# A change to a kernel

A Trainium2 kernel in raw Bass. Each change is traced through the code before it is run; then its result is given, and at the end why.

## The inputs

From the reference program:

~~~python
D_MODEL = 1024
BATCH = 1
SEQ = 256
DEPTH = 2
CHUNK = 64
Q_BLOCK = 128
NORM_EPS = 1e-6
NEG_INF = -1e30
N_EVEN = (DEPTH + 1) // 2
N_ODD = DEPTH // 2
RWKV_HEAD_DIM = 64
RWKV_WIDTH = D_MODEL // 2
RWKV_HEADS = RWKV_WIDTH // RWKV_HEAD_DIM
DECAY_LORA = 64
ICLR_LORA = 64
GATE_LORA = 160
RWKV_GN_EPS = 1e-5 * RWKV_HEAD_DIM
RWKV_SPLITS = (RWKV_WIDTH, 2 * RWKV_WIDTH, 3 * RWKV_WIDTH,
               3 * RWKV_WIDTH + DECAY_LORA, 3 * RWKV_WIDTH + DECAY_LORA + ICLR_LORA)
RWKV_COLS = 3 * RWKV_WIDTH + DECAY_LORA + ICLR_LORA + GATE_LORA
S5_WIDTH = D_MODEL - RWKV_WIDTH
S5_GROUP = 16
S5_GROUPS = S5_WIDTH // S5_GROUP
S5_STATE = 64
S5_DT_MIN = 1e-3
S5_DT_MAX = 1e-1
IN_COLS = RWKV_COLS + S5_WIDTH
MIX_WIDTH = RWKV_WIDTH + S5_WIDTH
DIFF_HEAD_DIM = 64
DIFF_V_DIM = 2 * DIFF_HEAD_DIM
DIFF_HEADS = D_MODEL // DIFF_V_DIM
DIFF_WIDTH = DIFF_HEADS * DIFF_V_DIM
MEM_LEN = 256
MEM_HEADS = 4
MEM_HEAD_DIM = D_MODEL // MEM_HEADS
D_FF = 2816
N_EXPERTS = 8
TOP_K = 2
def setup_inputs(seed=0):
    out = dict(first_inputs(seed))
    for name, value in second_inputs(seed + 1).items():
        if name != "x":
            out[name + "_2"] = value
    return out
def setup_inputs(seed=0):
    import zlib
    import numpy as np
    out = dict(_drawn_inputs(seed))
    spreads = {}
    factors = {'norm_xattn': 4.277,
     'norm_mem': 3.4,
     'xa_q_gain': 3.645,
     'xa_k_gain': 3.684,
     'rw_k_k': 7.463,
     's5_lam_re': 200.0,
     's5_b_glu': 2.719,
     'da_lam_q1': 25.817,
     'q_norm_2': 3.664,
     'conv_b_2': 5.832,
     'da_q_gain': 4.366,
     'da_k_gain': 4.727,
     'da_lam_k2': 4.632,
     'da_sub_gain': 4.121,
     'moe_b_router': 16.68}
    for name, (base, spread) in spreads.items():
        noise = np.random.default_rng([zlib.crc32(name.encode()), seed]).standard_normal(out[name].shape)
        drawn = base * np.exp(spread * noise) if base else spread * noise
        out[name] = jnp.asarray(drawn.astype(out[name].dtype))
    for name, factor in factors.items():
        out[name] = (out[name] * factor).astype(out[name].dtype)
    return out
~~~

## The kernel

This version passes the check below. Parts that the changes do not touch are left out, as marked.

~~~python
from contextlib import ExitStack
import numpy as np
import concourse.bass as bass
from concourse import mybir
F32 = mybir.dt.float32
F32R = mybir.dt.float32r
ALU = mybir.AluOpType
ACT = mybir.ActivationFunctionType
AX_X = mybir.AxisListType.X
P = 128
T = 256
TT = T // P
D = 1024
DT = D // P
# ... lines 15 to 20 left out
N_EXPERTS = 8
# ... lines 22 to 25 left out
SPLITS = 3
# ... lines 27 to 47 left out
    c["slots"] = np.tile(np.arange(T, dtype=f), (P, 1))
# ... lines 49 to 52 left out
    rows = [strict, upto, folded, -upto]
    half = np.arange(64)
# ... lines 55 to 58 left out
    rows.append(np.tile(np.eye(64, dtype=f), (2, 1)))
    c["chunk_masks"] = np.concatenate(rows, 1)
    half = 16
# ... lines 62 to 80 left out
        self.sem, self.base, self.total = sem, 0, 0
    def tick(self, n=1):
        self.total += n
        return n
    def at(self, n):
        return self.base + n
class Chunk:
    def __init__(self, slot, use, src, dst, pos):
        self.slot, self.use, self.src, self.dst, self.pos = slot, use, src, dst, pos
        self.release = None
def build(nc, ins, out, stop):
    with ExitStack() as ctx:
# ... lines 93 to 95 left out
        def sig(name):
            if name not in signals:
                signals[name] = Signal(ctx.enter_context(nc.semaphore(name)))
            return signals[name]
# ... lines 100 to 105 left out
        ident = sb("ident", P)
        ones = sb("ones", P)
# ... lines 108 to 112 left out
        both = ctx.enter_context(nc.psum_tensor("bank01", [P, 2, 512], F32))
        bank = [both[:, 0], both[:, 1]]
# ... lines 115 to 119 left out
        def take(*shape):
            n = int(np.prod(shape))
            v = scratch[:, used[0]:used[0] + n]
            used[0] += n
            assert used[0] <= SCRATCH, used[0]
            names = " ".join(f"a{k}" for k in range(len(shape)))
            if len(shape) == 1:
                return v
            return v.rearrange(f"p ({names}) -> p {names}", **{f"a{k}": shape[k] for k in range(len(shape))})
# ... lines 129 to 138 left out
        tiles_done = sig("tiles_done")
        landed = [sig(f"landed{i}") for i in range(RING)]
        phases = [0]
        block = ctx.enter_context(nc.Block())
# ... lines 143 to 147 left out
                def _(eng):
                    eng.drain().then_inc(fence.sem, 1)
                    eng.wait_ge(fence.sem, n)
# ... lines 151 to 177 left out
        def need(pe, c):
            pe.wait_ge(landed[c.slot].sem, 16 * (c.use + 1))
# ... lines 180 to 182 left out
            return pe.matmul(dst, l[1], r[0], start=False, stop=last_, skip_group_check=True)
        def ordered(eng, s, ins_):
# ... lines 185 to 190 stand in the diff
        def vec(name, src, n, w=P, rep=1):
            COLS[name] = at[0]
            for q in range(rep):
                loads.append((at[0], n, q * w, w, src))
# ... lines 195 to 220 left out
        at[0] = 2 * P
# ... lines 222 to 226 left out
        for a, n, off, w, src in loads:
# ... lines 228 to 238 left out
        NORM_AT = OP_AT - 5 * T - 8
# ... lines 240 to 245 left out
        x_col = scratch[:, NORM_AT + 2 * T:NORM_AT + 2 * T + 8]
        x_sum = scratch[:, NORM_AT + 2 * T + 8:NORM_AT + 3 * T + 8]
        x_sq = scratch[:, NORM_AT + 3 * T + 8:NORM_AT + 5 * T + 8].rearrange("p (a b) -> p a b", a=2)
        def rebase():
            for s in signals.values():
                s.base = s.total
        class Weights:
# ... lines 253 to 287 left out
            def need(self, pe, n):
                pe.wait_ge(self.rest.sem, n + 1)
        weights = Weights()
        evicted = sig("tiles_evicted")
        tile_no = [0]
        flow = {}
        x_hi, x_lo, x_squared, x_gathered = sig("x_hi"), sig("x_lo"), sig("x_squared"), sig("x_gathered")
        x_summed, x_rooted, h_new = sig("x_summed"), sig("x_rooted"), sig("h_new")
        def next_bank(pe):
            n = tile_no[0]
            tile_no[0] += 1
            if n >= 4:
                pe.wait_ge(evicted.sem, n - 3)
            return bank[n % 4]
        def tile3(pe, c, a, x, ready=None):
# ... lines 303 to 313 left out
        def wide_rows(pe, c, half, banks, x, between=None):
# ... lines 315 to 318 left out
            for t in range(TT):
# ... lines 320 to 324 left out
                if half or t:
                    mm.then_inc(tiles_done.sem, tiles_done.tick())
                    marks.append(tiles_done.total)
                if t == 0 and between is not None:
                    between(pe)
            weights.done[c] = tiles_done.total
            return marks
# ... lines 332 to 342 stand in the diff
                    pool.tensor_tensor(x_sum, x_sum, x_sq[:, n % 2], ALU.add).then_inc(x_gathered.sem, x_gathered.tick())
        def carry_hi(act, n, gain, plain, parts=x_parts):
            act.activation(x_plain[:, n] if plain else parts[:, 0, n], h[:, n], ACT.Copy, scale=gain(n))\
               .then_inc(x_hi.sem, x_hi.tick())
        def carry_square(act, n):
            if n >= 3:
                act.wait_ge(x_gathered.sem, x_gathered.at(n - 2))
            act.activation(x_sq[:, n % 2] if n else x_sum, h[:, n], ACT.Square).then_inc(x_squared.sem, x_squared.tick())
        def carry_lo(dve, n, gain, plain, parts=x_parts):
            if not plain:
                dve.wait_ge(x_hi.sem, x_hi.at(n + 1))
                dve.scalar_tensor_tensor(out=parts[:, 1, n], in0=h[:, n], scalar=gain(n),
                                         in1=parts[:, 0, n].bitcast(F32), op0=ALU.mult, op1=ALU.subtract)\
                   .then_inc(x_lo.sem, x_lo.tick())
        def sum_x(pe, full=True, rows=False):
            pe.wait_ge(x_gathered.sem, flow["gathered"])
            if full:
                mm = pe.matmul(bank[7][:, 0:T], ones[:], x_sum, start=True, stop=True)
            for t in range(TT if rows else 0):
                mm = pe.matmul(bank[7][:, T + 2 * t:T + 2 * t + 2], x_sum[:, t * P:(t + 1) * P], ones[:, 0:2], start=True,
                               stop=True)
            mm.then_inc(x_summed.sem, x_summed.tick())
        def root_x(act, full=True, rows=False, load=False):
            if load:
                act.preload_act_table_set(LN_EXP)
            act.wait_ge(x_summed.sem, x_summed.at(1))
# ... lines 369 to 380 left out
        def out_share(pe, c0, n, b, ks, ready):
            w, a = weights.view(c0 + n // 2), n % 2 * P
            for k in ks:
                pe.wait_ge(*ready(k))
                mm = three(pe, b[:, 0:T], [v[:, k, a:a + P] for v in w], [o_parts[:, i, k] for i in range(2)], k == 0, k == DT - 1)
            if ks[-1] == DT - 1:
# ... lines 387 to 393 stand in the diff
                first = begun[0]
            @block.tensor
            def _(pe):
                if begun:
                    banks = [begun[1]] + [next_bank(pe) for _ in range(3)]
                    weights.need(pe, c0 + 1)
                    out_share(pe, c0, 0, banks[0], (EARLY,), ready)
# ... lines 401 to 409 left out
            def _(dve):
                for n in range(DT):
                    dve.wait_ge(tiles_done.sem, marks[n])
                    dve.tensor_tensor(h[:, n], bank[(first + n) % 4][:, 0:T], h[:, n], ALU.add)\
                       .then_inc(evicted.sem, evicted.tick())
# ... lines 415 to 421 left out
            def _(act):
                for n in range(DT):
                    act.wait_ge(evicted.sem, first + n + 1)
                    carry_hi(act, n, gain, plain)
                    carry_square(act, n)
                    if n == 0 and early is not None:
# ... lines 428 to 434 stand in the diff
                for b in range(4):
                    dve.wait_ge(tiles_done.sem, made[b])
                    dve.tensor_tensor(h[:, 2 * b:2 * b + 2], banks[b][:, :].rearrange("p (a b) -> p a b", a=2),
                                      h[:, 2 * b:2 * b + 2], ALU.add).then_inc(h_new.sem, h_new.tick())
                    if b < 3 and used_up[b] is not None:
                        weights.lower(dve, used_up[b])
                    for q in range(2):
                        carry_lo(dve, 2 * b + q, gain, False)
                weights.lower(dve, used_up[3])
            @block.scalar
            def _(act):
                for b in range(4):
                    if b < 3 and used_up[b] is not None:
                        weights.upper(act, used_up[b])
                    act.wait_ge(h_new.sem, h_new.at(b + 1))
                    for q in range(2):
                        carry_hi(act, 2 * b + q, gain, False)
                    for q in range(2):
                        carry_square(act, 2 * b + q)
                weights.upper(act, used_up[3])
            gather_squares()
        def setup():
# ... lines 457 to 460 left out
            tables = take(5, P)
# ... lines 462 to 464 left out
            consts_in, rows_in, memory_in = sig("consts_in"), sig("rows_in"), sig("memory_in")
            vectors_in, late_in = sig("vectors_in"), sig("late_vectors_in")
            early, late = [c for c in pieces if c[0] < 2 * P], [c for c in pieces if c[0] >= 2 * P]
            turned, moved, cleared = sig("turned"), sig("moved"), sig("cleared")
            @block.gpsimd
            def _(pool):
                pool.memset(tables, 0.0).then_inc(cleared.sem, cleared.tick())
                pool.memset(ones[:], 1.0).then_inc(cleared.sem, cleared.tick())
                for c, v in ((EPS_COL, EPS), (ZERO_COL, 0.0), (GN_COL, 1e-5 * 64), (RS_COL, 9 * LN2), (ONE_COL, 1.0)):
                    pool.memset(misc[:, c:c + 1], v).then_inc(cleared.sem, cleared.tick())
            @block.sync
            def _(sp):
                sp.wait_ge(cleared.sem, cleared.at(1))
                for a, n, off, w, src in early:
                    sp.dma_start(tables[a % P:a % P + n, a // P, off:off + w], src)\
                      .then_inc(vectors_in.sem, vectors_in.tick(16))
# ... lines 481 to 535 left out
            def _(dve):
                for i, dst in enumerate((h, memn)):
                    for m in range(DT):
                        n = i * DT + m
                        dve.wait_ge(turned.sem, turned.at(n + 1))
                        dve.tensor_copy(dst[:, m], bank[n % 4][:, 0:T]).then_inc(dve_own.sem, dve_own.tick())
                for n in range(5):
                    dve.wait_ge(turned.sem, turned.at(2 * DT + n + 1))
                    dve.tensor_copy(col[:, n * P:(n + 1) * P], bank[(4 + n) % 8][:, 0:P])
# ... lines 545 to 548 left out
        EARLY = 5
        def attend(items, last, on=None, meanwhile=None):
# ... lines 551 to 556 left out
            if on is not None:
                o_sq, o_log, o_root = x_sq, x_log, x_root
            scored, soft_in, raised, weighed = sig("scored"), sig("soft_in"), sig("raised"), sig("weighed")
            turned, moved, mixed, stored = sig("turned"), sig("moved"), sig("mixed"), sig("out_copied")
            o_squared, o_summed, o_rooted, o_normed = (sig(n) for n in ("squared", "summed", "rooted", "normed"))
            o_hi, o_lo = sig("parts_hi"), sig("parts_lo")
            N = len(items)
            tail = 0 if on is None else 6
            tiles_before = tile_no[0]
            def head(i, lag):
                hd, odd = divmod(i - lag, 2)
                return hd if on is not None and not odd and 0 <= hd < N // 2 else None
# ... lines 569 to 571 left out
            def _(pe):
                for i in range(N + 3 + tail):
# ... lines 574 to 587 left out
                    if 2 <= i < N + 2:
# ... lines 589 to 595 left out
                        mm.then_inc(turned.sem, turned.tick())
                    if 3 <= i < N + 3:
# ... lines 598 to 600 left out
                        if j >= 2:
                            pe.wait_ge(stored.sem, stored.at(j - 1))
                        base, rows, vals, _ = items[j]["out"]
                        for m, val in enumerate(vals):
                            for kt in range(kts):
                                mm = pe.matmul(bank[6 + j % 2][base:base + rows, m * P:(m + 1) * P], val(kt),
                                               pt[:, j % 3, kt], start=kt == 0, stop=kt == kts - 1)
# ... lines 608 to 618 stand in the diff
                    if i < N:
                        nk = items[i]["nk"]
# ... lines 621 to 645 left out
                    if 4 <= i < N + 4:
                        j = i - 4
                        base, rows, vals, dst = items[j]["out"]
# ... lines 649 to 668 left out
            def _(act):
                for i in range(N + 2 + tail):
                    if i < N:
                        nk = items[i]["nk"]
                        for c in range(C):
                            act.wait_ge(soft_in.sem, soft_in.at(C * i + c + 1))
                            if i >= 4:
                                act.wait_ge(turned.sem, turned.at(i - 3))
# ... lines 677 to 679 left out
                    if 2 <= i < N + 2:
                        j = i - 2
                        nk = items[j]["nk"]
                        act.wait_ge(turned.sem, turned.at(j + 1))
                        if j >= 3:
                            act.wait_ge(mixed.sem, mixed.at(j - 2))
# ... lines 686 to 699 stand in the diff
                        ordered(act, act_own, act.activation(o_log, bank[3][:, 0:T], ACT.Ln, scale=1.0 / P,
                                                             bias=misc[:, EPS_COL:EPS_COL + 1]))
# ... lines 702 to 704 left out
            return (stored.sem, stored.base) if on is None else (o_lo.sem, o_lo.base)
        def cross_attention(l, plan_, memory=None):
            rebase()
# ... lines 708 to 714 left out
            if memory:
                buckets, table, future, vec_ = take(384), take(6), take(384), take(384)
                consts_in, boarded = sig("consts_in"), sig("bias_boarded")
# ... lines 718 to 723 left out
            heads = [[2 * i, 2 * i + 1] for i in range(4)]
            G = 4 if memory else 8
            N = 2 * G + (0 if memory else 4)
            first, marks = tile_no[0], []
            squared, summed, rooted, normed = sig("squared"), sig("summed"), sig("rooted"), sig("normed")
            m_hi, m_lo, cleared = sig("parts_hi"), sig("parts_lo"), sig("cleared")
# ... lines 730 to 734 left out
            def gain(n):
                return colv("xa_q_gain" if n < 8 else "xa_k_gain", 1, 2 * l + n % 2)
            @block.gpsimd
            def _(pool):
                pool.memset(no_bias, 0.0).then_inc(cleared.sem, cleared.tick())
# ... lines 740 to 856 left out
        def up_and_down(xp, acts, c0, free, ready, after=None, wide=False, begin=None, emptied=None,
                        by_token=None):
# ... lines 859 to 993 left out
            def _(pool):
                for i in range(0, FT, 2):
                    for j in (i, i + 1):
                        pool.wait_ge(gated.sem, gated.at(j + 1))
                        if j >= 2:
                            pool.wait_ge(multiplied.sem, multiplied.at(j - 1))
                        pool.tensor_tensor(sgr[:, j % 2], sg[:, j % 2], x_root, ALU.mult)\
                            .then_inc(widened.sem, widened.tick())
                    for j in (i, i + 1):
                        rest_of_act(pool, j, prod, acts)
# ... lines 1004 to 1025 left out
        def load_const(dst, name, where=None):
            s_ = sig("consts_in")
            @block.scalar
            def _(act):
                act.dma_start(dst, ins[name]).then_inc(s_.sem, s_.tick(16))
        def diff_mixer(plan_):
# ... lines 1032 to 1038 left out
            lam_ready, summed_lam, consts_in = sig("lam_ready"), sig("summed_lam"), sig("consts_in")
            squared, summed, rooted, normed = sig("squared"), sig("summed"), sig("rooted"), sig("normed")
            cleared = sig("cleared")
            load_const(distance, "c_distance")
            ready, first, marks = x_ready(), tile_no[0], []
            N, LAM_AT = 2 * DT + 4, 4
            @block.gpsimd
            def _(pool):
                pool.memset(kz, 0.0).then_inc(cleared.sem, cleared.tick())
                pool.wait_ge(consts_in.sem, consts_in.at(16))
                for hd in range(DT):
                    pool.tensor_scalar(bias[:, hd], distance, -8.0 * 2.0 ** (-8.0 * (hd + 1) / DT), None, ALU.mult)\
                        .then_inc(cleared.sem, cleared.tick())
# ... lines 1052 to 1106 left out
            def _(dve):
# ... lines 1108 to 1128 left out
                for n in range(N):
# ... lines 1130 to 1142 left out
                    i_.then_inc(evicted.sem, evicted.tick())
# ... lines 1144 to 1152 left out
                dve.wait_ge(cleared.sem, cleared.at(1 + DT))
            items = []
            for hd in range(DT):
                for qt in range(TT):
                    qs, nk = slice(qt * P, (qt + 1) * P), (qt + 1) * P
                    items.append({
                        "nk": nk, "scale": 0.125, "ready": (normed.sem, normed.at(DT)),
                        "comps": [([(q[:, hd, qs], kz[:, hd, c, 0:nk])], bias[:, hd, T - nk:T]) for c in range(2)],
# ... lines 1161 to 1172 stand in the diff
        def together3(pe, specs, x, ready, between=None):
            banks = [next_bank(pe) for _ in specs]
            for c in sorted({c for c, _ in specs}):
                weights.need(pe, c)
            marks = []
            for k in range(DT):
                if k == DT - 1 and between is not None:
# ... lines 1180 to 1189 left out
        def enter(gain, first_chunk):
            arrived, carried = sig("moe_h_back"), x_lo.total - DT
            rebase()
            @block.scalar
            def _(act):
                for n in range(DT):
                    act.wait_ge(arrived.sem, n // 2 + 1)
                    carry_hi(act, n, gain, False)
                    carry_square(act, n)
                weights.upper(act, first_chunk + 2)
            @block.vector
            def _(dve):
                weights.lower(dve, first_chunk + 2)
# ... lines 1203 to 1232 left out
        def down_sums(made, y, upper=None, lower=None, load=True):
# ... lines 1234 to 1250 left out
            def _(dve):
                for b in range(3):
                    if b:
                        dve.wait_ge(x_squared.sem, x_squared.at(b + 1))
                        if b > 1:
                            dve.wait_ge(x_gathered.sem, x_gathered.at(b - 1))
                        dve.tensor_tensor(pairs[0], pairs[0], pairs[b], ALU.add)\
                           .then_inc(x_gathered.sem, x_gathered.tick())
# ... lines 1259 to 1261 left out
            def _(pe):
                pe.wait_ge(x_gathered.sem, x_gathered.at(2))
                for q in range(2):
                    pe.matmul(sums, ones[:], y[:, q], start=q == 0, stop=False)
                pe.wait_ge(x_squared.sem, x_squared.at(4))
# ... lines 1267 to 1272 stand in the diff
            def _(dve):
                dve.wait_ge(x_rooted.sem, root)
                for n in range(DT + 2):
                    if n < DT:
                        dve.scalar_tensor_tensor(out=y[:, n], in0=src(n) if src else y[:, n], scalar=post(n), in1=x_root, op0=ALU.mult,
                                                 op1=ALU.mult).then_inc(scaled.sem, scaled.tick())
                    m = 0 if n == 0 else n - 1
                    if n != 1 and m < DT:
                        dve.wait_ge(scaled.sem, scaled.at(m + 1))
# ... lines 1282 to 1294 left out
            def _(dve):
                weights.lower(dve, left)
            @block.scalar
            def _(act):
                for n in range(DT):
                    act.wait_ge(added.sem, added.at(n + 1))
                    carry_hi(act, n, gain, False)
                    carry_square(act, n)
                weights.upper(act, left)
# ... lines 1304 to 1310 left out
            def _(dve):
                weights.lower(dve, left + 1)
                weights.lower(dve, left + 2)
            @block.scalar
            def _(act):
                for n in range(DT):
                    act.wait_ge(added.sem, added.at(n + 1))
                    carry_hi(act, n, gain, False, x_first)
                    carry_square(act, n)
                weights.upper(act, left + 1)
                weights.upper(act, left + 2)
# ... lines 1322 to 1340 left out
        def hybrid(l, plan_, wide):
# ... lines 1342 to 1354 left out
            o_rows = take(TT, D)
# ... lines 1356 to 1365 left out
            consts_in, cleared = sig("consts_in"), sig("cleared")
# ... lines 1367 to 1369 left out
            def _(act):
                act.dma_start(row_f, ins["b_f_2"][l:l + 1].to_broadcast([P, 6])).then_inc(consts_in.sem, consts_in.tick(16))
# ... lines 1372 to 1381 left out
            c_, f_, a_ = plan_["c"], plan_["f"], plan_["a"]
# ... lines 1383 to 1393 left out
            base = evicted.total
# ... lines 1395 to 1397 left out
            def _(pool):
                pool.wait_ge(evicted.sem, base + place["kr", 0] + 1)
                pool.memset(spread, 0.0).then_inc(cleared.sem, cleared.tick())
# ... lines 1401 to 1585 left out
            for m in range(DT):
                for qt in range(TT):
                    qs, nk = slice(qt * P, (qt + 1) * P), (qt + 1) * P
                    heads = []
# ... lines 1590 to 1599 left out
            stored = attend_rows(pairs, used_up[order[-1]] + SPLITS, o_rows, (normed.sem, normed.at(4)), first_out)
            release(0)
            return lambda k_: (stored[0], stored[1] + k_ + 1)
        def attend_rows(pairs, last, o_rows, ready, begin):
# ... lines 1604 to 1607 left out
            turned, moved, mixed, stored, inverted = sig("turned"), sig("moved"), sig("mixed"), sig("out_copied"), sig("inverted")
            o_turned, o_hi, o_lo = sig("o_turned"), sig("parts_hi"), sig("parts_lo")
            N, t0 = len(pairs), tile_no[0]
            def o_bank(m):
                return bank[(t0 + (3 if m < DT - 1 else 1)) % 4]
# ... lines 1613 to 1615 left out
            def weighed(n):
                return bank[6 + n % 2][:, 0:130].rearrange("p (q c) -> p q c", q=2)
# ... lines 1618 to 1623 stand in the diff
                for n in range(N + 7):
                    if n < 3:
                        pe.wait_ge(evicted.sem, t0 - 2 if n < 2 else t0)
                    if n < N:
                        if n >= 3:
                            pe.wait_ge(soft_in.sem, soft_in.at(2 * n - 4))
# ... lines 1630 to 1635 stand in the diff
                        pe.wait_ge(raised.sem, raised.at(2 * j + 2))
                        if j >= 2:
                            pe.wait_ge(moved.sem, moved.at(j - 1))
                        for q in range(2):
                            for kt in range(kts):
                                i = q * kts + kt
                                mm = pe.transpose(bank[4 + j % 2][:, i * P:(i + 1) * P], p[:, j % 3, q, kt * P:(kt + 1) * P],
                                                  ident[:])
                        mm.then_inc(turned.sem, turned.tick())
                    if 3 <= n < N + 3:
# ... lines 1646 to 1648 left out
                        if j >= 2:
                            pe.wait_ge(stored.sem, stored.at(j - 1))
                        for q, (_, _, _, val) in enumerate(pairs[j][2]):
                            for kt in range(kts):
                                mm = pe.matmul(weighed(j)[:, q], pt[:, j % 2, q * kts + kt], val[:, kt], start=kt == 0,
                                               stop=kt == kts - 1)
                        mm.then_inc(mixed.sem, mixed.tick())
# ... lines 1656 to 1670 stand in the diff
                    dve.wait_ge(o_hi.sem, o_hi.at(m + 1))
                    dve.tensor_tensor(o_parts[:, 1, m], o_bank(m)[:, 0:T], o_parts[:, 0, m].bitcast(F32), ALU.subtract)\
                       .then_inc(o_lo.sem, o_lo.tick())
# ... lines 1674 to 1726 left out
        def conv_ffn(l, plan_, gain, x_first):
# ... lines 1728 to 1738 left out
            scaled, normed = sig("y_scaled"), sig("normed")
# ... lines 1740 to 1745 left out
            def free(pe, n):
# ... lines 1747 to 1761 left out
                                       "ready": lambda k: (x_lo.sem, x_lo.at(k + 1))},
# ... lines 1763 to 1853 left out
            def _(pool):
                for i in range(FT):
                    rest_of_act(pool, i, prod, acts)
# ... lines 1857 to 1889 left out
            def _(pool):
                for t in range(TT):
                    pool.wait_ge(squared.sem, squared.at(2 * t + 1))
                    pool.tensor_scalar(eps[:, t:t + 1], sums[:, 2 * t:2 * t + 1], EPS, None, ALU.add)\
                        .then_inc(based.sem, based.tick())
# ... lines 1895 to 1917 left out
            def _(act):
                store(act, 2)
                act.wait_ge(stored.sem, stored.at(64))
# ... lines 1921 to 2118 left out
            def _(pool):
                pool.memset(wide, 0.0).then_inc(zeroed.sem, zeroed.tick())
                pool.memset(ct[:, 0:2], 0.0).then_inc(zeroed.sem, zeroed.tick())
                for t in range(DT):
                    pool.wait_ge(k_rooted.sem, k_rooted.at(t // 4 + 1))
                    pool.tensor_tensor(k0[:, t], k0[:, t], krs[:, t // 2], ALU.mult).then_inc(k_normed.sem, k_normed.tick())
# ... lines 2125 to 2205 left out
                def o(i_):
                    ordered(dve, dve_own, i_)
# ... lines 2208 to 2317 left out
        def rwkv(y, v0, mixed, late, plan_):
            kept, room, zone, (r, k, v, lo), lw, om, w = mixed
            memg, v_last = late
            H, CH = 8, T // P
# ... lines 2322 to 2336 left out
            def _(pool):
                pool.memset(resets, 1.0).then_inc(reset_in.sem, reset_in.tick())
                pool.wait_ge(reset_in.sem, reset_in.at(1))
                pool.memset(resets.rearrange("p j (c t) -> p j c t", c=CH)[:, :, :, 0:1], 0.0)\
                    .then_inc(reset_in.sem, reset_in.tick())
# ... lines 2342 to 2465 left out
                def o(i_):
                    ordered(dve, dve_own, i_)
# ... lines 2468 to 2740 left out
            def _(dve):
                def o(i_):
                    ordered(dve, dve_own, i_)
# ... lines 2744 to 2774 left out
                for n in range(LV * NG + 1):
# ... lines 2776 to 2781 left out
                    if n >= 1:
                        k_ = n - 1
# ... lines 2784 to 2900 left out
        def moe(c0, o_ready, gain, gain_next):
            release(0)
            E = N_EXPERTS
            mark, xt_at = used[0], used[0]
            xt_parts = [take_parts("xt_hi", TT, D),
# ... lines 2906 to 2912 stand in the diff
            count, crowd = take(E), take(E)
# ... lines 2914 to 2945 stand in the diff
                pe.matmul(bank[7][:, E:TT * E], ones[:], pick[:, 0], start=False, stop=True, skip_group_check=True)\
                  .then_inc(placed.sem, placed.tick())
                for t in range(TT):
                    mm = pe.matmul(bank[6][:, 0:E], ones[:], pick[:, t], start=t == 0, stop=t == TT - 1)
                mm.then_inc(placed.sem, placed.tick())
            @block.scalar
# ... lines 2952 to 2962 stand in the diff
                def o(i_):
                    ordered(dve, dve_own, i_)
                def wide(v_):
# ... lines 2966 to 2989 stand in the diff
                o(dve.tensor_tensor(gates, one, wide(top[:, 5]), ALU.mult))
                o(dve.tensor_tensor(two, two, wide(top[:, 6]), ALU.mult))
                o(dve.tensor_tensor(gates, gates, two, ALU.add))
                rows_root = x_col[:, 0:4].rearrange("p (t two) -> p t two", two=2)[:, :, 0:1]
                o(dve.tensor_tensor(scaled_gates, gates, rows_root.to_broadcast([P, TT, E]), ALU.mult))
                for q in range(2):
                    dve.tensor_copy(choice[:, :, q, 1:2], rows_root)
                dve.wait_ge(placed.sem, placed.at(1))
                dve.tensor_copy(place, bank[7][:, 0:TT * E].rearrange("p (t e) -> p t e", t=TT))\
                   .then_inc(counted.sem, counted.tick())
# ... lines 3000 to 3045 left out
            gathered, fetched, tokens_lo, gate_in, gate_out, done = (
# ... lines 3047 to 3384 left out
            def dve_fast(dve):
# ... lines 3386 to 3438 left out
                for half in range(2):
                    wait(dve, y_out, E - 1, half + 1)
                    c_ = slice(half * 512, (half + 1) * 512)
                    dve.tensor_tensor(ye_parts[:, 1, c_], bank[4 + half][:, :], ye_parts[:, 0, c_].bitcast(F32), ALU.subtract)\
                       .then_inc(y_last.sem, 1)
                for b in range(4):
                    add_back(E, b, bank[(6, 7, 4, 5)[b]][:, :], b - 3, h_back)
# ... lines 3446 to 3448 left out
                for n in (DT - 2, DT - 1):
# ... lines 3450 to 3455 stand in the diff
                gather(pe, 1, FREE)
                pair_wait(pe, fetched, 0, 1)
                shares(pe, FIRST_HI[0])
                pe.wait_ge(crowd_known.sem, crowd_known.at(1))
# ... lines 3460 to 3467 left out
            def _(act):
                act.wait_ge(turned.sem, turned.at(4))
# ... lines 3470 to 3472 left out
                act.wait_ge(crowd_known.sem, crowd_known.at(1))
# ... lines 3474 to 3483 left out
            def _(dve):
                dve.wait_ge(counted.sem, counted.at(1))
                make_slots(dve, 0)
                dve.wait_ge(counted.sem, counted.at(2))
# ... lines 3488 to 3497 stand in the diff
                with dve.If(many == 0):
                    dve_fast(dve)
                with dve.Else():
                    dve.wait_ge(weights_hi.sem, weights_hi.base + 2)
                    pair_wait(dve, gathered, 0, 9)
                    with dve.Fori(0, E) as e:
# ... lines 3504 to 3525 left out
        ready = cross_attention(0, {"q": p_["q0"]}, (k0, v0))
        out_and_carry(p_["o0"], ready, lambda n: colv("norm_ffn", 1, n))
        swiglu(p_, lambda n: colv("norm_mix", 1, DT + n))
        begun, ready = diff_mixer(p_)
        out_and_carry(p_["da_o"], ready, lambda n: colv("norm_xattn", 1, DT + n), begun=begun)
        ready = cross_attention(1, {"q": p_["q1"], "k": p_["kv1"], "v": p_["kv1"] + 4})
        plans = moe(p_["o1"], ready, lambda n: colv("norm_ffn", 1, DT + n), lambda n: colv("ln_mix_pre_2", 1, n))
        enter(lambda n: colv("ln_mix_pre_2", 1, n), plans[0]["c"])
        for l, p_ in enumerate(plans):
# ... lines 3535 to 3542 left out
            gain = lambda n, l=l: colv("ln_ffn_pre_2", 1, l * DT + n)
# ... lines 3544 to 3582 left out
~~~

## The check

Each version is built for the chip and then run in the instruction-level simulator with its race detector on. The run must end, and the outputs must be finite and agree with the reference within bounds. A version can fail by a data race, a semaphore race, a deadlock, NaN or inf, wrong values, a read of memory that it has not written, or a refusal by the build. The simulator fills memory that was never written with NaN and refuses most reads of bytes that still belong to an earlier tile.

## Change 1, to the kernel above

~~~diff
--- before.py
+++ after.py
@@ -185,6 +185,9 @@
             ins_.then_inc(s.sem, s.tick())
             eng.wait_ge(s.sem, s.total)
         act_own, dve_own = sig("act_own"), sig("dve_own")
+        def stay_on(pe, b, count):
+            for _ in range(count):
+                pe.matmul(bank[b][:, 0:P], ones[:], ones[:], start=True, stop=True)
         COLS = {}
         loads = []
         at = [0]
@@ -332,11 +335,11 @@
         def x_ready():
             base = flow["x_lo"]
             return lambda k: (x_lo.sem, base + k + 1)
-        def gather_squares():
-            flow["x_hi"], flow["x_lo"], flow["gathered"] = x_hi.base, x_lo.base, x_gathered.base + DT - 1
+        def gather_squares(count=DT):
+            flow["x_hi"], flow["x_lo"], flow["gathered"] = x_hi.base, x_lo.base, x_gathered.base + count - 1
             @block.gpsimd
             def _(pool):
-                for n in range(1, DT):
+                for n in range(1, count):
                     pool.wait_ge(x_squared.sem, x_squared.at(n + 1))
                     if n > 1:
                         pool.wait_ge(x_gathered.sem, x_gathered.at(n - 1))
@@ -387,7 +390,7 @@
                 mm.then_inc(tiles_done.sem, tiles_done.tick())
                 weights.done[c0 + n // 2] = tiles_done.total
                 return tiles_done.total
-        def out_and_carry(c0, ready, gain, plain=False, early=None, begun=None):
+        def out_and_carry(c0, ready, gain, plain=False, early=None, begun=None, last_square=True):
             rebase()
             marks, first = [], tile_no[0]
             if begun:
@@ -428,7 +431,7 @@
                         early(act)
                     if n % 2:
                         weights.upper(act, c0 + n // 2 + SPLITS)
-            gather_squares()
+            gather_squares(DT if last_square else DT - 1)
         def pairs_and_carry(made, banks, gain, used_up):
             @block.vector
             def _(dve):
@@ -608,11 +611,11 @@
                         mm.then_inc(mixed.sem, mixed.tick())
                     hd = head(i, 7)
                     if hd is not None:
-                        if hd == N // 2 - 1:
-                            meanwhile(pe, (o_lo.sem, o_lo.base))
                         pe.wait_ge(o_squared.sem, o_squared.at(hd + 1))
                         pe.matmul(bank[3][:, 0:T], ones[:], o_sq[:, hd % 2], start=True, stop=True)\
                           .then_inc(o_summed.sem, o_summed.tick())
+                        if hd >= N // 2 - 2:
+                            meanwhile(pe, (o_lo.sem, o_lo.base), range(EARLY - 1) if hd < N // 2 - 1 else (EARLY - 1,))
             @block.vector
             def _(dve):
                 for i in range(N + 4 + tail):
@@ -686,14 +689,14 @@
                         act.activation(pt[:, j % 3, 0:nk // P],
                                        bank[4 + j % 2][:, 0:nk].rearrange("p (a b) -> p a b", b=P),
                                        ACT.Copy).then_inc(moved.sem, moved.tick())
+                    hd = head(i, 6)
+                    if hd is not None:
+                        act.wait_ge(stored.sem, stored.at(2 * hd + 2))
+                        act.activation(o_sq[:, hd % 2], on[:, hd % 4], ACT.Square).then_inc(o_squared.sem, o_squared.tick())
                     hd = head(i, 8)
                     if hd is not None:
                         act.wait_ge(o_normed.sem, o_normed.at(hd + 1))
                         act.activation(o_parts[:, 0, hd], on[:, hd % 4], ACT.Copy).then_inc(o_hi.sem, o_hi.tick())
-                    hd = head(i, 6)
-                    if hd is not None:
-                        act.wait_ge(stored.sem, stored.at(2 * hd + 2))
-                        act.activation(o_sq[:, hd % 2], on[:, hd % 4], ACT.Square).then_inc(o_squared.sem, o_squared.tick())
                     hd = head(i, 7)
                     if hd is not None:
                         act.wait_ge(o_summed.sem, o_summed.at(hd + 1))
@@ -1161,12 +1164,13 @@
                         "out": (0, P, [lambda kt_, m=hd: v[:, kt_, m * P:(m + 1) * P]], on[:, hd % 4:hd % 4 + 1, qs])})
             release(XP_AT)
             begun = []
-            def first_heads(pe, o_done):
+            def first_heads(pe, o_done, heads):
                 c0 = plan_["da_o"]
-                begun.append(tile_no[0])
-                begun.append(next_bank(pe))
-                weights.need(pe, c0)
-                out_share(pe, c0, 0, begun[1], range(EARLY), lambda k_: (o_done[0], o_done[1] + k_ + 1))
+                if not begun:
+                    begun.append(tile_no[0])
+                    begun.append(next_bank(pe))
+                    weights.need(pe, c0)
+                out_share(pe, c0, 0, begun[1], heads, lambda k_: (o_done[0], o_done[1] + k_ + 1))
             stored = attend(items, chunk_of(N - 1) + SPLITS, on, first_heads)
             release(0)
             return begun, lambda k_: (stored[0], stored[1] + k_ + 1)
@@ -1267,6 +1271,7 @@
                 for q in range(2):
                     mm = pe.matmul(sums, ones[:], y[:, 6 + q], start=False, stop=q == 1)
                 mm.then_inc(x_summed.sem, x_summed.tick())
+                stay_on(pe, (tile_no[0] + 1) % 4, 13)
         def add_y(y, root, post, after, src=None):
             added, scaled = sig("h_added"), sig("y_scaled")
             @block.vector
@@ -1618,6 +1623,13 @@
             def whole(n, lag):
                 m = n - lag
                 return m // 2 if m % 2 == 0 and 0 <= m // 2 < DT else None
+            def turn_o(pe, m):
+                pe.wait_ge(stored.sem, stored.at(2 * m + 2))
+                if 0 < m < DT - 1:
+                    pe.wait_ge(o_lo.sem, o_lo.at(m))
+                for t in range(TT):
+                    mm = pe.transpose(o_bank(m)[:, t * P:(t + 1) * P], o_rows[:, t, m * P:(m + 1) * P], ident[:])
+                mm.then_inc(o_turned.sem, o_turned.tick())
             @block.tensor
             def _(pe):
                 pe.wait_ge(*ready)
@@ -1630,6 +1642,9 @@
                         for q, ((l, r), _, _, _) in enumerate(pairs[n][2]):
                             mm = pe.matmul(scores(n, q), l, r, start=True, stop=True)
                         mm.then_inc(scored.sem, scored.tick())
+                    m = whole(n, 6)
+                    if m is not None and m < DT - 2:
+                        turn_o(pe, m)
                     if 2 <= n < N + 2:
                         j = n - 2
                         kts = pairs[j][1] + 1
@@ -1656,15 +1671,10 @@
                         if j == N - 2:
                             begin(pe, range(1), (o_lo.sem, o_lo.base))
                     m = whole(n, 5)
-                    if m is not None:
+                    if m is not None and m >= DT - 2:
                         if m == DT - 1:
                             begin(pe, range(1, 3), (o_lo.sem, o_lo.base))
-                        pe.wait_ge(stored.sem, stored.at(2 * m + 2))
-                        if 0 < m < DT - 1:
-                            pe.wait_ge(o_lo.sem, o_lo.at(m))
-                        for t in range(TT):
-                            mm = pe.transpose(o_bank(m)[:, t * P:(t + 1) * P], o_rows[:, t, m * P:(m + 1) * P], ident[:])
-                        mm.then_inc(o_turned.sem, o_turned.tick())
+                        turn_o(pe, m)
                 begin(pe, range(3, DT - 1), (o_lo.sem, o_lo.base))
             def rest_of_o(dve, m):
                 if m is not None:
@@ -2906,7 +2916,7 @@
                         nc.alloc_sbuf_tensor_at("xt_lo", [P, TT, D], F32R, offset=memn_at)]
             minus = take_parts("minus", P)
             slots, before = take(T), take(P)
-            wr, lg, row_b = take(DT, E), take(TT, E), take(E)
+            lg, row_b = take(TT, E), take(E)
             eq, one, two, two_l = (take(TT, E) for _ in range(4))
             pick, gates, place, scaled_gates = (take(TT, E) for _ in range(4))
             choice, share = take(TT, 2, 2), take(2, 2)
@@ -2914,32 +2924,60 @@
             top = take(8, TT)
             routing = used[0]
             x, row_l = x_plain, take(E)
+            wr, by_expert, pick_expert, restart = take(DT, 32), take(T), take(E), take(TT, E)
             assert used[0] <= NORM_AT
-            consts_in = sig("consts_in")
+            consts_in, cleared, gathered_rows = sig("consts_in"), sig("cleared"), sig("rows_in")
             def tables(act):
-                for dst, name in ((wr, "router_view"), (row_b[0:1], "moe_b_router"), (before, "c_before"), (slots, "c_slots")):
+                act.wait_ge(cleared.sem, cleared.total)
+                for dst, name in ((wr[:, :, 0:E], "router_view"), (row_b[0:1], "moe_b_router"), (before, "c_before"), (slots, "c_slots")):
                     act.dma_start(dst, ins[name]).then_inc(consts_in.sem, consts_in.tick(16))
-            out_and_carry(c0, o_ready, gain, True, tables)
+            def router(pe, ks):
+                for k in ks:
+                    mm = pe.matmul(bank[4][32 * (k % 4):32 * (k % 4) + 32, 0:T], wr[:, k], x[:, k], start=k < 4, stop=k >= 4,
+                                   tile_position=(0, 32 * (k % 4)))
+                return mm
+            rebase()
+            @block.gpsimd
+            def _(pool):
+                pool.wait_ge(evicted.sem, tile_no[0] + 1)
+                pool.memset(wr, 0.0).then_inc(cleared.sem, cleared.tick())
+            out_and_carry(c0, o_ready, gain, True, tables, last_square=False)
+            all_squares, free = x_squared.total, tile_no[0]
+            turned, copied, routed, chosen, placed = (sig(n) for n in ("turned", "copied", "routed", "chosen", "placed"))
+            rested, crowd_known, counted = sig("scaled"), sig("moe_crowd"), sig("moe_counted")
             arrived = flow["x_hi"]
             rebase()
-            turned, copied, routed, chosen, placed = (sig(n) for n in ("turned", "copied", "routed", "chosen", "placed"))
-            rested, crowd_known, counted = sig("scaled"), sig("moe_crowd"), sig("moe_counted")
             @block.tensor
             def _(pe):
+                def turns(n):
+                    half, t = divmod(n, 2)
+                    for m in range(4):
+                        mm = pe.transpose(bank[(free + n) % 4][:, m * P:(m + 1) * P], x[:, 4 * half + m, t * P:(t + 1) * P],
+                                          ident[:])
+                    mm.then_inc(turned.sem, turned.tick())
                 pe.wait_ge(consts_in.sem, consts_in.total)
-                pe.matmul(bank[6][:, 0:E], ones[0:1, :], row_b[0:1, :], start=True, stop=True)
-                for k in range(DT):
-                    pe.wait_ge(x_hi.sem, arrived + k + 1)
-                    for t in range(TT):
-                        mm = pe.matmul(bank[4 + t][:, 0:E], x[:, k, t * P:(t + 1) * P], wr[:, k], start=k == 0,
-                                       stop=k == DT - 1)
+                pe.matmul(bank[5][:, TT * E:(TT + 1) * E], ones[0:1, :], row_b[0:1, :], start=True, stop=True)
+                pe.wait_ge(x_hi.sem, arrived + 4)
+                router(pe, range(4))
+                for n in range(2):
+                    turns(n)
+                pe.wait_ge(x_hi.sem, arrived + DT)
+                router(pe, range(4, DT)).then_inc(routed.sem, routed.tick())
+                pe.wait_ge(x_gathered.sem, flow["gathered"])
+                pe.wait_ge(x_squared.sem, all_squares)
+                for t in range(TT):
+                    for q, src in enumerate((x_sum, x_sq[:, (DT - 1) % 2])):
+                        mm = pe.matmul(bank[7][:, T + 2 * t:T + 2 * t + 2], src[:, t * P:(t + 1) * P], ones[:, 0:2],
+                                       start=q == 0, stop=q == 1)
+                mm.then_inc(x_summed.sem, x_summed.tick())
+                pe.wait_ge(gathered_rows.sem, gathered_rows.at(1))
+                for t in range(TT):
+                    mm = pe.matmul(bank[5][:, t * E:(t + 1) * E], by_expert[:, t * P:(t + 1) * P], pick_expert, start=True,
+                                   stop=True)
                 mm.then_inc(routed.sem, routed.tick())
-                sum_x(pe, full=False, rows=True)
-                for n in range(4):
-                    t, half = divmod(n, 2)
-                    for m in range(4):
-                        mm = pe.transpose(bank[n][:, m * P:(m + 1) * P], x[:, 4 * half + m, t * P:(t + 1) * P], ident[:])
-                    mm.then_inc(turned.sem, turned.tick())
+                for n in range(2, 4):
+                    turns(n)
+                stay_on(pe, 6, 8)
                 pe.wait_ge(chosen.sem, chosen.at(1))
                 picks = pick.rearrange("p t e -> p (t e)")
                 pe.matmul(bank[7][:, 0:TT * E], before, picks, start=True, stop=False, skip_group_check=True)
@@ -2952,11 +2990,11 @@
             def _(act):
                 root_x(act, full=False, rows=True)
                 for n in range(4):
-                    t, half = divmod(n, 2)
+                    half, t = divmod(n, 2)
                     act.wait_ge(turned.sem, turned.at(n + 1))
-                    act.activation(xt_parts[0][:, t, half * 512:(half + 1) * 512], bank[n][:, :], ACT.Copy)\
+                    act.activation(xt_parts[0][:, t, half * 512:(half + 1) * 512], bank[(free + n) % 4][:, :], ACT.Copy)\
                        .then_inc(copied.sem, copied.tick())
-                act.wait_ge(chosen.sem, chosen.at(1))
+                act.wait_ge(chosen.sem, chosen.at(2))
                 act.activation(top[:, 3], top[:, 2], ACT.Exp).then_inc(chosen.sem, chosen.tick())
             @block.vector
             def _(dve):
@@ -2966,24 +3004,29 @@
                     return v_[:, :, None].to_broadcast([P, TT, E])
                 def first_of(hit, src, dst):
                     o(dve.tensor_tensor(eq, src, wide(hit), ALU.is_equal))
-                    for t in range(TT):
-                        o(dve.tensor_tensor_scan(two_l[:, t], ones[:, 0:E], eq[:, t], 0.0, ALU.mult, ALU.add))
+                    o(dve.tensor_tensor_scan(two_l.rearrange("p t e -> p (t e)"), restart.rearrange("p t e -> p (t e)"),
+                                             eq.rearrange("p t e -> p (t e)"), 0.0, ALU.mult, ALU.add))
                     o(dve.scalar_tensor_tensor(out=dst, in0=two_l, scalar=1.0, in1=eq, op0=ALU.is_le, op1=ALU.mult))
                 dve.tensor_scalar(minus[:], ident[:], -1.0, None, ALU.mult)
+                dve.memset(restart, 1.0)
+                o(dve.memset(restart[:, 1:TT, 0:1], 0.0))
+                o(dve.tensor_reduce(pick_expert, ident[:].rearrange("p (q e) -> p e q", q=4)[:, 0:E], AX_X, ALU.add))
                 dve.wait_ge(routed.sem, routed.at(1))
-                o(dve.tensor_copy(row_l, bank[6][:, 0:E]))
+                dve.tensor_copy(by_expert, bank[4][:, 0:T]).then_inc(gathered_rows.sem, gathered_rows.tick())
+                dve.wait_ge(routed.sem, routed.at(2))
+                o(dve.tensor_copy(row_l, bank[5][:, TT * E:(TT + 1) * E]))
                 dve.wait_ge(x_rooted.sem, x_rooted.at(1))
                 for t in range(TT):
-                    o(dve.scalar_tensor_tensor(out=lg[:, t], in0=bank[4 + t][:, 0:E], scalar=x_col[:, 2 * t:2 * t + 1],
+                    o(dve.scalar_tensor_tensor(out=lg[:, t], in0=bank[5][:, t * E:(t + 1) * E], scalar=x_col[:, 2 * t:2 * t + 1],
                                                in1=row_l, op0=ALU.mult, op1=ALU.add))
                 o(dve.tensor_reduce(top[:, 0], lg, AX_X, ALU.max))
                 first_of(top[:, 0], lg, one)
                 o(dve.scalar_tensor_tensor(out=lg, in0=one, scalar=MASKED, in1=lg, op0=ALU.mult, op1=ALU.add))
                 o(dve.tensor_reduce(top[:, 1], lg, AX_X, ALU.max))
                 first_of(top[:, 1], lg, two)
-                o(dve.tensor_tensor(top[:, 2], top[:, 1], top[:, 0], ALU.subtract))
                 dve.tensor_tensor(pick, one, two, ALU.add).then_inc(chosen.sem, chosen.tick())
-                dve.wait_ge(chosen.sem, chosen.at(2))
+                dve.tensor_tensor(top[:, 2], top[:, 1], top[:, 0], ALU.subtract).then_inc(chosen.sem, chosen.tick())
+                dve.wait_ge(chosen.sem, chosen.at(3))
                 o(dve.tensor_scalar(top[:, 4], top[:, 3], 1.0, None, ALU.add))
                 o(dve.reciprocal(top[:, 5], top[:, 4]))
                 o(dve.tensor_tensor(top[:, 6], top[:, 3], top[:, 5], ALU.mult))
@@ -3450,6 +3493,7 @@
                     carry_rest(dve, n)
             @block.tensor
             def _(pe):
+                stay_on(pe, 4, 4)
                 pair_wait(pe, one_hot, 0, 1)
                 gather(pe, 0, FIRST_HI, True)
                 pe.wait_ge(rested.sem, rested.at(4))
@@ -3488,10 +3532,10 @@
                 ordered(dve, dve_own, dve.tensor_reduce(crowd[:, 1:2], count, AX_X, ALU.max))
                 dve.tensor_copy(crowd[:, 0:1].bitcast(mybir.dt.int32), crowd[:, 1:2]).then_inc(crowd_known.sem, crowd_known.tick())
                 for n in range(4):
-                    t, half = divmod(n, 2)
+                    half, t = divmod(n, 2)
                     c_ = slice(half * 512, (half + 1) * 512)
                     dve.wait_ge(copied.sem, copied.at(n + 1))
-                    dve.tensor_tensor(xt_parts[1][:, t, c_], bank[n][:, :], xt_parts[0][:, t, c_].bitcast(F32), ALU.subtract)\
+                    dve.tensor_tensor(xt_parts[1][:, t, c_], bank[(free + n) % 4][:, :], xt_parts[0][:, t, c_].bitcast(F32), ALU.subtract)\
                        .then_inc(rested.sem, rested.tick())
                 dve.wait_ge(crowd_known.sem, crowd_known.at(1))
                 many = crowded(dve)
~~~

### Trace

1. The hunks, in order.
- `stay_on`: filler matmuls into `bank[b][:, 0:P]`, no semaphore.
- `gather_squares(count)` and `last_square`: Pool adds `count - 1` squares to `x_sum`.
- `attend` PE: `meanwhile` is called twice, after the `o_summed` matmul.
- `attend` Act: the square moves before the hi copy.
- `first_heads`: takes `heads` and opens its bank once.
- `down_sums`: 13 fillers into bank `(tile_no[0] + 1) % 4`.
- `attend_rows`: `turn_o` runs at lag 6 for m < 6.
- `moe`: `wr` becomes [P, 8, 32], zeroed by Pool; new `by_expert`, `pick_expert`, `restart`. The router is column-tiled into bank 4, logits go to bank 5, and transposes go to banks `(free + n) % 4` with half outermost. Act and DVE indices follow.
- `chosen` rises to three counts; fillers go into banks 6 and 4.

2. `gather_squares` in moe: count = 7. Pool runs n = 1..6, so `x_gathered` gains 6 and `flow["gathered"]` is base + 6. Act's n = 7 square goes to `x_sq[:, 1]` after `x_gathered.at(5)`, by which time square 5 in that slot has been added. PE waits for base + 6 and for `all_squares`, then adds `x_sum` and `x_sq[:, 1]`. The eight squares are all covered.

3. `meanwhile`: N = 16, so hd = 6 at i = 19 and hd = 7 at i = 21. The first call takes heads 0..3 and the second head 4. Does PE wait for an `o_lo` that needs a later sum? Heads 0..4 were summed by i = 15, and the matmul for the current head is issued before the call. `begun` is filled only once. No cycle appears.

4. Act order in `attend`: square hd comes at i = 2hd + 6, and the hi copy of hd - 1 comes in the same trip. Slot `o_sq[:, hd % 2]` was last read for hd - 2, whose `o_summed` Act awaited at i = 2hd + 3. The reuse is ordered.

5. `turn_o`: m = 0 at n = 6, m = 3 at n = 12, m = 5 at n = 16; m = 6 and 7 stay at lag 5, n = 17 and 19. Pair 2m + 1 is mixed at n = 2m + 4, before either place. The `o_lo.at(m)` wait before reuse of the bank moved with the function. The order over m is unchanged.

6. `down_sums` fillers: PE has passed `x_squared.at(4)`. The bank holding `sums` is in a left-out line, as are the banks that `src(n)` names in `add_y`, so no fault can be rested here.

7. `wr`: Pool waits `evicted` ≥ `tile_no[0] + 1`, the first output tile, then clears it. Act's `tables` runs at n = 0, after that eviction, and waits `cleared.total` before the DMA into `wr[:, :, 0:E]`. Pool's memset precedes its gather loop, so Act's later `x_gathered` waits can be met. The growth is 472 words per partition; the space total cannot be formed.

8. Router arithmetic: for k = 0 and 4 the output is partitions 0..31 of bank 4, for k = 3 and 7 it is 96..127. Start on k < 4 clears only that quadrant; the Trainium skill's PSUM page makes the zero region bank × quadrant. The zeroed columns of `wr` fill all 32 rows, so `by_expert` reads no unwritten row. `pick_expert[p, e]` is 1 where p % 32 = e, so the second matmul adds the four quadrants. Values are right.

9. Bank 5: the bias is at columns 16..23, logits at 0..15. Later starts clear bits, not data. DVE reads after `routed.at(2)`.

10. `restart`: two DVE memsets overlap with no wait between, the second under `o`. They share one queue, and the scans read after the second's wait. Page text shows danger for a read after a write on this engine; this pair is write after write on a FIFO engine. It remains a lesser doubt. The scan over 16 elements restarts at element 8 because the factor there is 0.

11. `chosen`: `pick` gives 1, `top[:, 2]` gives 2, Act waits 2 and gives 3, DVE waits 3. PE needs 1. The counts agree.

12. Transposes: what held bank `(free + n) % 4` before? With `first` the tile number at entry to `out_and_carry`, eight tiles are made and DVE reads tile n from `bank[(first + n) % 4][:, 0:T]`. Thus `free` = first + 8. `turns(0)` writes bank first % 4, last held by output tile 4; `turns(1)` writes the bank of output tile 5.

13. Which waits cover those reads? `next_bank` for tile first + 7 waits `evicted` ≥ first + 4, meaning tiles 0..3. Then PE executes `pe.wait_ge(x_hi.sem, arrived + 4)`. Act issues its fourth hi copy after `act.wait_ge(evicted.sem, first + n + 1)` with n = 3, again first + 4. Tile 4's read signals first + 5 and tile 5's signals first + 6.

14. Could another wait close it? `consts_in.total` comes from DMAs issued at Act's n = 0. `weights.need` for the last chunk, c0 + 3, rests on splits issued in the n = 1 part of the Act loop and presumably its DVE counterpart; DVE's own lines there are left out. `router(pe, range(4))` adds no wait. `x_hi` ≥ `arrived + DT` implies all eight evictions, but stands after `turns(0)` and `turns(1)`. Before the change all four transposes followed the wait for the last `x_hi`, so this protection was lost by the move.

15. Therefore DVE's `h` addition reading tile 4 or 5 and PE's transpose into that bank are unordered by any printed line. The transpose writes columns 0..511, including the 0..255 DVE reads. Queue order on PE does not order DVE. In the usual timing tiles 5 to 7 take long enough for DVE to finish, so values may survive; the ordering still does not exist. `turns(2)` and `turns(3)` follow the full wait and are sound.

16. Remaining fillers: bank 6 in moe is written and later used by PE in order; bank 4 is refilled after PE waited for `gathered_rows`, which DVE raised after its copy. Both close.

17. Ranking: the unordered PE write over output tiles 4 and 5 is met first, at `turns(0)`. The memset pair and the unseen `down_sums` banks are weaker. The forecast is a data race on a PSUM bank; the reservation is the left-out body of the output projection, which might carry an extra wait.

Verdict before the run: it fails with a data race (chance of passing: 20 in 100).

### Result

The version failed with a data race.

~~~text
PsumBankConflict: PSUM bank conflict (core 0): PE WRITE(bank01) and the earlier DVE READ(bank01) both use PSUM bank 1, partitions 0-31, and nothing orders them: the earlier instruction is DVE instruction #880 and engine PE is only synchronized with DVE instructions through #879.
Prior Instruction I-9163 : DVE TensorTensor wait:S[tiles_done]>=168 out=[dt.float32@h_set+1024:[[2048, 128], [1, 256]]] in=[dt.float32@bank01_set+512:[[1024, 128], [1, 256]], dt.float32@h_set+1024:[[2048, 128], [1, 256]]] op=AluOpType.add  update:S[tiles_evicted]++1
Current Instruction I-9237 :  PE Matmult out=[dt.float32@bank01_set+512:[[1024, 128], [1, 128]]] in=[dt.float32@ident_set:[[128, 128], [1, 128]], dt.float32@scratch_set+17216:[[33600, 128], [1, 128]]] start_tensor_calc=True stop_tensor_calc=True is_transpose=True tile_size=(128, 128) tile_position=(0, 0) 
~~~

## Trying a fix

Steps 12 to 15 found this fault. DVE #880 reads `bank01_set+512`, bank 1, for tile 4, since `h_set+1024` is `h[:, 4]`; PE's transpose in `turns(0)` follows DVE only through #879. The repair must await each bank's own eviction. Step 10's memset pair also gets its missing wait.

~~~diff
--- before.py
+++ after.py
@@ -2952,4 +2952,5 @@
                 def turns(n):
                     half, t = divmod(n, 2)
+                    pe.wait_ge(evicted.sem, free + n - 3)
                     for m in range(4):
                         mm = pe.transpose(bank[(free + n) % 4][:, m * P:(m + 1) * P], x[:, 4 * half + m, t * P:(t + 1) * P],
@@ -3009,5 +3010,5 @@
                     o(dve.scalar_tensor_tensor(out=dst, in0=two_l, scalar=1.0, in1=eq, op0=ALU.is_le, op1=ALU.mult))
                 dve.tensor_scalar(minus[:], ident[:], -1.0, None, ALU.mult)
-                dve.memset(restart, 1.0)
+                o(dve.memset(restart, 1.0))
                 o(dve.memset(restart[:, 1:TT, 0:1], 0.0))
                 o(dve.tensor_reduce(pick_expert, ident[:].rearrange("p (q e) -> p e q", q=4)[:, 0:E], AX_X, ALU.add))
~~~

With `free` equal to first + 8, `turns(0)` waits for first + 5 evictions and `turns(1)` for first + 6, the counts that DVE's reads of tiles 4 and 5 raise. DVE needs no transpose for them, so no cycle arises. No space or signal total moves except `dve_own`, which counts itself. The chief risk is a second fault behind this one, in the left-out gather lines or the banks of the `down_sums` fillers; a pass is still more likely. Chance of passing: 72 in 100.

The patched version passed the check.

The run confirms that the patched version passes; it was not run on a chip. The wait in `turns` cures the fault. For `turns(2)` and `turns(3)` it adds nothing, as `x_hi` at `arrived + DT` already implies it. Given up is only the start of the first two turns before tiles 4 and 5 are read out. The wait between the memsets was not tested alone, so nothing shows that it was "missing"; the left-out gather lines and `down_sums` banks brought no second fault in this run.

## Why change 1 failed

A write to a PSUM bank that another engine still reads in the same quadrant must be ordered after that read, by a direct wait or by one that implies it: the transposes into `bank[(free + n) % 4]` need `evicted` at first + 5 + n. Before the change, the `x_hi` waits up to k = 7 stood ahead of every transpose and implied all eight evictions. By the Trainium skill's PSUM page, the chip does not arbitrate a TensorE write against a VectorE read in one bank and quadrant: it raises `PSUM_COLLISION`, and the read mostly gets wrong data. How often the two would overlap was not run.

The trace in hindsight. Steps 12 to 15 decided it, and they hold. Tile 5, the other half of the same finding, is not named by the message; the wait for `turns(1)` covers it.

Step 6 rested on left-out lines, and step 14 partly did ("presumably its DVE counterpart"). The message bears out that no unseen wait ordered PE behind tile 4's read. Step 15's remark that values may survive is a guess, not run.

Step 10's doubt about the overlapping memsets is not settled: the message does not name them, and the patched version puts a wait between them, so no run shows the pair without it past the first fault.

To carry over. When a change moves writes to a reused buffer, here a PSUM bank, ahead of a wait, recount which reads of that buffer the remaining waits imply: a wait on the input's readiness (here four copies) need not cover the last reader of the output bank.
